# A change to a kernel

A Trainium2 kernel in raw Bass. Each change is traced through the code before it is run; then its result is given, and at the end why.

## The inputs

From the reference program:

~~~python
D_MODEL = 1024
BATCH = 1
SEQ = 512
DEPTH = 1
GDN_HEADS = 8
GDN_HEAD_DIM = 128
GDN_WIDTH = GDN_HEADS * GDN_HEAD_DIM
SSD_HEADS = 16
SSD_HEAD_DIM = 64
SSD_WIDTH = SSD_HEADS * SSD_HEAD_DIM
SSD_GROUPS = 2
SSD_STATE = 128
BC_WIDTH = SSD_GROUPS * SSD_STATE
MIX_WIDTH = GDN_WIDTH + SSD_WIDTH
CONV_K = 7
CHUNK = 64
N_EXPERTS = 16
EXPERT_FF = 512
EC_FACTOR = 2
EPS = 1e-6
DT_MIN = 1e-3
DT_MAX = 0.1
CONV_CH = 3 * GDN_WIDTH + SSD_WIDTH + 2 * BC_WIDTH
GATE_CH = GDN_WIDTH + SSD_WIDTH
SCALAR_CH = 4 * GDN_HEADS + 2 * SSD_HEADS
PROJ_OUT = CONV_CH + GATE_CH + SCALAR_CH
F32 = jnp.float32
DEPTH_2 = 2
HEAD_DIM = 64
MLA_HEADS = 6
MLA_NOPE = 64
MLA_ROPE = 32
MLA_V = 64
MLA_Q_LORA = 256
MLA_KV_LORA = 128
NSA_HEADS = 6
NSA_KV_HEADS = 2
NSA_GROUP = NSA_HEADS // NSA_KV_HEADS
NSA_BRANCHES = 3
CMP_LEN = 32
CMP_STRIDE = 16
CMP_HIDDEN = 128
SEL_LEN = 64
SEL_TOPK = 16
WINDOW = 512
SB_HEADS = 4
D_MIX = MLA_HEADS * MLA_V + NSA_HEADS * HEAD_DIM + SB_HEADS * HEAD_DIM
def setup_inputs(seed=0):
    out = dict(first_inputs(seed))
    for name, value in second_inputs(seed + 1).items():
        if name != "x":
            out[name + "_2"] = value
    return out
def setup_inputs(seed=0):
    import zlib
    import numpy as np
    out = dict(_drawn_inputs(seed))
    spreads = {}
    factors = {'conv_b': 3.464,
     'gdn_norm_w': 4.628,
     'ssd_D': 6.873,
     'ssd_norm_w': 3.528,
     'norm2_w': 3.378,
     'ffn1_norm_2': 4.707,
     'mix_norm_2': 4.656,
     'mla_q_norm_2': 8.0,
     'mla_kv_norm_2': 8.0,
     'nsa_gate_bias_2': 5.224,
     'nsa_cmp_pos_k_2': 8.0,
     'ffn2_norm_2': 5.405,
     'final_norm_2': 8.184,
     'nsa_cmp_pos_v_2': 4.308}
    for name, (base, spread) in spreads.items():
        noise = np.random.default_rng([zlib.crc32(name.encode()), seed]).standard_normal(out[name].shape)
        drawn = base * np.exp(spread * noise) if base else spread * noise
        out[name] = __import__('jax').numpy.asarray(drawn.astype(out[name].dtype))
    for name, factor in factors.items():
        out[name] = (out[name] * factor).astype(out[name].dtype)
    return out
~~~

## The kernel

This version passes the check below. Parts that the changes do not touch are left out, as marked.

~~~python
from contextlib import ExitStack, contextmanager
import concourse.bass as bass
import numpy as np
# ... lines 4 to 9 stand in the diff
AX = mybir.AxisListType.X
P = 128
T = 512
D = 1024
KD = D // P
NT = T // P
SLAB = 2048
# ... lines 17 to 40 left out
def stage(nc, m, name):
    with nc.Block(name) as block:
        yield block, Sems(m.signals)
    nc.all_engine_barrier(sems_to_clear=range(m.signals[0].num, m.signals[-1].num + 1))
class Chain:
    def __init__(self, eng, sem):
        self.eng, self.sem, self.n = eng, sem, 0
# ... lines 48 to 58 left out
def tok(t):
    return slice(t * P, (t + 1) * P)
# ... lines 61 to 64 left out
        ins = pe.matmul(out, weights(k), moving(k), start=(k == 0), stop=(k == n - 1))
    return ins
def columns(m, i, half, width=P):
    w = m.ring[:, i % SLOTS, :].rearrange("p (k n) -> p k n", k=KD)
    return lambda k: w[:, k, half * P:half * P + width]
def norm_stage(nc, m, name, src, gain, dst, tiles=KD, width=D):
    with stage(nc, m, name) as (block, sem):
        squared, summed, rooted, mean, chain = sem(5)
# ... lines 73 to 83 left out
        def _(pe):
            for k in range(tiles):
                pe.wait_ge(squared, k + 1)
                pe.matmul(m.ps[:, 0, :], m.ones, sq[:, k % 2, :], start=(k == 0),
                          stop=(k == tiles - 1)).then_inc(summed, 1)
# ... lines 89 to 100 left out
        def sb(what, *shape, dt=F32R):
            return ctx.enter_context(nc.sbuf_tensor(f"{name}_{what}", [P, *shape], dt))
# ... lines 103 to 256 left out
        def sb(what, *shape):
            return ctx.enter_context(nc.sbuf_tensor(f"{name}_{what}", [P, *shape], F32R))
# ... lines 259 to 264 left out
            def _(sp):
                for i in range(n_slabs):
                    if i >= SLOTS:
                        sp.wait_ge(split, 2 * (i - SLOTS + 1))
                    sp.dma_start(m.ring[:, i % SLOTS, :], slabs[first + i]).then_inc(landed[i % SLOTS], 16)
# ... lines 270 to 317 left out
        half = rot // 2
# ... lines 319 to 348 left out
    bias, a_log = cut(m.work, 768, 64), cut(m.work, 832, 48)
# ... lines 350 to 353 left out
        loaded, projected, act_in, act_out, chain, summed = sem(6)
        @block.sync
        def _(sp):
            sp.dma_start(w, io["w_scal"]).then_inc(loaded, 16)
            sp.dma_start(bias, io["scal_bias"].partition_broadcast(P)).then_inc(loaded, 16)
            sp.dma_start(a_log, io["scal_a_log"].partition_broadcast(P)).then_inc(loaded, 16)
# ... lines 360 to 396 left out
            link(dve.scalar_tensor_tensor(flat["step"], soft, 0.0, tmp, ALU.max, ALU.add))
# ... lines 398 to 425 left out
    tiles = n_conv + n_gate
# ... lines 427 to 438 left out
        def _(pool):
            for dst, src in copies:
                pool.tensor_copy(dst, src)
# ... lines 442 to 470 left out
    gate = cut(w, 6 * T, 2, T)
    at = [8 * T]
# ... lines 473 to 482 left out
    upto, after = (m.upto_f, m.upto_b), (m.after_f, m.after_b)
# ... lines 484 to 487 left out
        squared, summed, shifted, rooted, chain = sem(5)
# ... lines 489 to 498 left out
        def _(pe):
            for n in range(4):
                pe.wait_ge(squared, n + 1)
                pe.matmul(m.ps[:, n, :], m.ones, sq[:, n, :, :].rearrange("p t i -> p (t i)"), start=True,
                          stop=True).then_inc(summed, 1)
# ... lines 504 to 519 left out
        turned, laid, rowed, chain, freed, decays, decayed = sem(7)
# ... lines 521 to 554 left out
                dve.tensor_tensor(v_in[:, i, :, :], by_chunk(2 + hh), wide(cur["beta"][:, :, d, hh]),
                                  ALU.mult).then_inc(freed, 1)
# ... lines 557 to 568 left out
        def _(act):
            for i in range(4):
                for half, dst in ((0, q_dec), (1, dec)):
                    act.wait_ge(decays, 2 * i + half + 1)
                    act.activation(dst[:, i, :, :].rearrange("p t i -> p (t i)"), m.ps[:, 2 * i + half, :],
                                   ACT.Exp).then_inc(decayed, 1)
    with stage(nc, m, "gdn_scores") as (block, sem):
        scored, chain = sem(2)
# ... lines 577 to 595 left out
        def _(pool):
            for piece in (x, xt):
                for i in range(4):
                    pool.tensor_copy(piece[:, i, :, :], m.ident.unsqueeze(1).to_broadcast([P, NT, P]))
    with stage(nc, m, "gdn_inverse") as (block, sem):
        first, copied, filled, updated = sem(4)
# ... lines 602 to 623 left out
        def _(act):
            for l in range(levels):
                for i in range(4):
                    act.wait_ge(first, 4 * l + i + 1)
                    act.activation(xp[:, i, :, :].rearrange("p t i -> p (t i)"), m.ps[:, 2 * i, :], ACT.Copy)\
                        .then_inc(copied, 1)
# ... lines 630 to 644 left out
        ub, ob, sb = (4, 7), (5, 0), (6, 1)
# ... lines 646 to 721 left out
        added, squared, summed, shifted, rooted, chain = sem(6)
        both = [o[:, hh, :, :].rearrange("p t i -> p (t i)") for hh in range(2)]
# ... lines 724 to 733 left out
        def _(pe):
            for hh in range(2):
                pe.wait_ge(squared, hh + 1)
                pe.matmul(m.ps[:, hh, :], m.ones, back[hh], start=True, stop=True).then_inc(summed, 1)
# ... lines 738 to 754 left out
    c, gate = cut(w, 0, 6, T), cut(w, 6 * T, 4, T)
    at = [10 * T]
# ... lines 757 to 765 left out
    c_dec, score = cut(m.ring_flat, 0, 8, T), cut(m.ring_flat, 8 * T, 8, T)
    gu = cut(m.norm_tmp, 0, 2, NT, P)
    cur = m.cur_ssd
    upto, after = (m.upto_f, m.upto_b), (m.after_f, m.after_b)
# ... lines 770 to 776 left out
        turned, crossed = sem(2)
# ... lines 778 to 787 left out
        def _(act):
            act.wait_ge(turned, 1)
            act.activation(b_tok.rearrange("p t i -> p (t i)"), m.ps[:, 0, :], ACT.Copy)
# ... lines 791 to 805 left out
        fresh, chain = sem(2)
# ... lines 807 to 830 left out
        laid, decays, decayed, scored, y_done, chain, y_read = sem(7)
# ... lines 832 to 902 left out
        squared, summed, mean, rooted, chain = sem(5)
# ... lines 904 to 906 left out
        def _(act):
            for i in range(4):
                act.activation(sq[:, i, :], y[:, i, :], ACT.Square).then_inc(squared, 1)
            act.wait_ge(mean, 1)
            act.activation(rstd, rstd, ACT.Sqrt).then_inc(rooted, 1)
        @block.tensor
        def _(pe):
            for i in range(4):
                pe.wait_ge(squared, i + 1)
                ins = pe.matmul(m.ps[:, 0, :], m.ones, sq[:, i, :], start=(i == 0), stop=(i == 3))
            ins.then_inc(summed, 1)
# ... lines 918 to 934 left out
    peak, total = cut(w, small + 256, NT), cut(w, small + 260, NT)
# ... lines 936 to 940 left out
        loaded, logits, exped, shifted, normed, turned, placed, back, chain = sem(9)
        @block.sync
        def _(sp):
            sp.dma_start(router, io["w_router"]).then_inc(loaded, 16)
# ... lines 945 to 960 left out
        def _(act):
            act.wait_ge(shifted, 1)
            act.activation(affinity, affinity, ACT.Exp).then_inc(exped, 1)
# ... lines 964 to 987 left out
        turned, copied, picked, weighted, gathered, put_done, freed, put_read = sem(8)
# ... lines 989 to 1127 left out
        done, chain = sem(2)
        @block.tensor
        def _(pe):
            for k in range(KD):
                product(pe, m.ps[:, k, :], lambda pair: y[:, pair, tok(k)], lambda pair: put[:, pair, :],
                        NE // 2).then_inc(done, 1)
        @block.vector
        def _(dve):
            for k in range(KD):
                dve.wait_ge(done, k + 1)
                dve.tensor_tensor(m.resid[:, k, :], m.ps[:, k, :], m.resid[:, k, :], ALU.add)
MLA_H, NSA_H, SB_H = 6, 6, 4
HD = 64
NOPE, ROPE = 64, 32
QK = NOPE + ROPE
NCMP = T // 16 - 1
CMP_LEN = 32
GATES = 3 * NSA_H
C_Q, C_KV, K_PE, N_Q, N_KC, N_KS, N_KW, N_VC, S_Q, S_K, TILES2 = 0, 2, 3, 4, 7, 8, 9, 10, 11, 13, 15
V_SEL, V_WIN, V_SB = 0, 2 * HD, 4 * HD
@contextmanager
def mixer2_memory(nc, m):
    with ExitStack() as ctx:
        def sb(what, *shape):
            return ctx.enter_context(nc.sbuf_tensor(f"mix2_{what}", [P, *shape], F32))
# ... lines 1153 to 1158 left out
        b.v = sb("values", NT, T)[:, :, :]
        b.gates = sb("gates", NT, GATES)[:, :, :]
# ... lines 1161 to 1184 stand in the diff
    with ExitStack() as ctx:
        def sb(what, *shape):
            return ctx.enter_context(nc.sbuf_tensor(f"project_{what}", [P, *shape], F32R))
        x_hi, x_lo = sb("x_hi", KD, T), sb("x_lo", KD, T)
        w_hi, w_lo = sb("w_hi", 2, SLAB), sb("w_lo", 2, SLAB)
        with stage(nc, m, "mix_project") as (block, sem):
            landed = sem(2)
            x_hi_done, x_done, hi_done, split, projected, read_v, read_a = sem(7)
            @block.sync
            def _(sp):
                for i in range(n_slabs):
                    if i >= 2:
                        sp.wait_ge(split, i - 1)
                    sp.dma_start(m.ring[:, i % 2, :], slabs[i]).then_inc(landed[i % 2], 16)
            @block.tensor
            def _(pe):
# ... lines 1201 to 1204 left out
                for n in range(TILES2 + 1):
                    i, at = n // 2, n % 2 * P
# ... lines 1207 to 1229 left out
            def _(act):
                def hi_part(i):
# ... lines 1232 to 1234 left out
                    act.activation(w_hi[:, i % 2, :], m.ring[:, i % 2, :], ACT.Copy).then_inc(hi_done, 1)
                hi_part(0)
                for k in range(KD):
                    act.activation(x_hi[:, k, :], x[:, k, :], ACT.Copy).then_inc(x_hi_done, 1)
                hi_part(1)
                for i in range(n_slabs - 2):
# ... lines 1241 to 1247 stand in the diff
                for t in (1, 3):
                    act.wait_ge(projected, TILES2 + 2 + t)
                    act.activation(b.v[:, t, :], m.ps[:, 4 + t, :], ACT.Copy)
            @block.vector
            def _(dve):
                def lo_part(i):
                    dve.wait_ge(hi_done, i + 1)
                    dve.tensor_tensor(w_lo[:, i % 2, :], m.ring[:, i % 2, :], w_hi[:, i % 2, :].bitcast(F32),
                                      ALU.subtract).then_inc(split, 1)
                lo_part(0)
                for k in range(KD):
                    dve.wait_ge(x_hi_done, k + 1)
                    dve.tensor_tensor(x_lo[:, k, :], x[:, k, :], x_hi[:, k, :].bitcast(F32), ALU.subtract)\
                        .then_inc(x_done, 1)
                lo_part(1)
# ... lines 1263 to 1269 stand in the diff
                                  m.gate_bias.unsqueeze(1).to_broadcast([P, NT, GATES]), ALU.add)\
                    .then_inc(read_v, 1)
# ... lines 1272 to 1274 left out
def rope_stage(nc, m, name, tiles, tmp, after=None):
    with stage(nc, m, name) as (block, sem):
        turned, read, scaled, chain, done, swapped = sem(6)
        @block.tensor
        def _(pe):
            for n, (x, turn, _, _) in enumerate(tiles):
                if n >= 4:
                    pe.wait_ge(read, n - 3)
                rows = x.shape[0]
                pe.matmul(m.ps[0:rows, n % 4, :], turn[0:rows, 0:rows], x, start=True, stop=True)\
                    .then_inc(turned, 1)
        @block.gpsimd
        def _(pool):
            for n, (x, _, cos, _) in enumerate(tiles):
                pool.wait_ge(turned, n + 1)
                pool.tensor_tensor(x, x, cos[0:x.shape[0]], ALU.mult).then_inc(scaled, 1)
        @block.vector
        def _(dve):
            for n, (x, _, _, sin) in enumerate(tiles):
                rows = x.shape[0]
# ... lines 1295 to 1302 left out
            def _(sp):
                sp.wait_ge(done, len(tiles))
                for dst, src in after:
                    sp.dma_start(dst, src).then_inc(swapped, 16)
                sp.wait_ge(swapped, 16 * len(after))
def mla_project(nc, m, b, slabs):
    with stage(nc, m, "mla_project") as (block, sem):
        ring = m.ring[:, 0, :]
        landed, projected, read_v, read_a = sem(4)
# ... lines 1312 to 1314 left out
        def _(sp):
            sp.dma_start(m.ring[:, 0, :], slabs[10]).then_inc(landed, 16)
        @block.tensor
        def _(pe):
            pe.wait_ge(landed, 16)
            for n in range(2 * MLA_H):
                h = n // 2
                if n >= 4:
                    pe.wait_ge(read_a if n % 2 else read_v, (n - 4) // 2 + 1)
# ... lines 1324 to 1330 left out
            for t in range(NT):
                pe.matmul(m.ps[:, 4 + t, 0:MLA_H * HD].rearrange("p (h n) -> p h n", h=MLA_H),
                          b.f[:, C_KV, tok(t)], w_kv[:, :, NOPE:], start=True, stop=True)\
                    .then_inc(projected, 1)
        @block.vector
# ... lines 1336 to 1342 stand in the diff
        @block.scalar
        def _(act):
            for h in range(MLA_H):
                act.wait_ge(projected, 2 * h + 2)
                act.activation(b.k[0:NOPE, h, :], m.ps[0:NOPE, (2 * h + 1) % 4, :], ACT.Copy).then_inc(read_a, 1)
        @block.gpsimd
        def _(pool):
            for h in range(MLA_H):
                pool.tensor_copy(b.k[NOPE:QK, h, :], b.f[NOPE:QK, K_PE, :])
def compress(nc, m, b, slabs):
    with stage(nc, m, "compress") as (block, sem):
        landed = sem(4)
        blocks_in, hidden_done, cleared, cubed, tanhed, ready, small_done, chain = sem(8)
        @block.sync
        def _(sp):
            for i in range(4):
                sp.dma_start(m.ring[:, i, :], slabs[11 + i]).then_inc(landed[i], 16)
        @block.gpsimd
        def _(pool):
            for n in range(2):
                for g in range(2):
                    pool.memset(b.blocks[g * HD:(g + 1) * HD, n, :, (1 - g) * NCMP:(2 - g) * NCMP], 0.0)\
                        .then_inc(cleared, 1)
        @block.vector
        def _(dve):
            link = Chain(dve, chain)
            for n, (tile, pos) in enumerate(((N_KC, "pos_k"), (N_VC, "pos_v"))):
                x = b.f[:, tile, :].rearrange("p (n l) -> p l n", l=16)
                for g in range(2):
                    rows, at = slice(g * HD, (g + 1) * HD), slice(g * NCMP, (g + 1) * NCMP)
# ... lines 1373 to 1390 left out
        def _(act):
            act.wait_ge(cubed, 1)
            act.activation(b.tmp, b.tmp, ACT.Tanh, scale=0.7978845608028654).then_inc(tanhed, 1)
        @block.tensor
        def _(pe):
# ... lines 1396 to 1407 left out
            for g in range(2):
                for base in (0, HD):
                    pe.matmul(m.ps[base:base + HD, 4, g * NCMP:(g + 1) * NCMP], b.col["w2_k"], hid[:, g, :],
                              start=True, stop=True)
# ... lines 1412 to 1502 stand in the diff
            def marked(ins):
                nonlocal steps
# ... lines 1505 to 1554 stand in the diff
    n_units = len(units)
    span = lambda t: slice(t * P, T)
# ... lines 1557 to 1559 left out
    beta = lambda e, t: piece(1, e, t)
    rem = lambda e, t: piece(2, e, t)
    bank = lambda e, t: m.ps[:, NT * e + t, span(t)]
    with stage(nc, m, f"sticks_{pair}") as (block, sem):
        scored, absed, logged, rem_done, suffixed, added, exped, masked, summed, chain, scaled, mins = sem(12)
        @block.tensor
        def _(pe):
            for e, t in units:
                rows = slice(e * HD, (e + 1) * HD)
                q, k = b.f[rows, S_Q + pair, span(t)], b.f[rows, S_K + pair, tok(t)]
                pe.matmul(bank(e, t), k, q, start=True, stop=True).then_inc(scored, 1)
            for e in range(2):
                pe.wait_ge(rem_done, NT * (e + 1))
                for t in range(NT):
                    ins = pe.matmul(bank(e, t), m.after_f, rem(e, t), start=True, stop=(t == NT - 1))
                    for later in range(t + 1, NT):
                        ins = pe.matmul(m.ps[:, NT * e + t, span(later)], m.ones, rem(e, later), start=False,
                                        stop=(later == NT - 1))
                    ins.then_inc(suffixed, 1)
# ... lines 1579 to 1590 stand in the diff
                act.wait_ge(scored, n + 1)
                act.activation(rem(e, t), bank(e, t), ACT.Copy, scale=scale).then_inc(scaled, 1)
            for n, (e, t) in enumerate(units):
                act.wait_ge(scaled, n + 1)
                act.activation(soft(e, t), rem(e, t), ACT.Abs).then_inc(absed, 1)
            for n, (e, t) in enumerate(units):
                act.wait_ge(absed, n + 1)
                act.activation(soft(e, t), soft(e, t), ACT.Exp, scale=-1.0).then_inc(absed, 1)
            for n, (e, t) in enumerate(units):
                act.wait_ge(absed, n_units + n + 1)
                act.activation(soft(e, t), soft(e, t), ACT.Ln, bias=1.0).then_inc(logged, 1)
            for n, (e, t) in enumerate(units):
                act.wait_ge(added, n + 1)
                act.activation(beta(e, t), beta(e, t), ACT.Exp).then_inc(exped, 1)
        @block.vector
        def _(dve):
            link = Chain(dve, chain)
            for n, (e, t) in enumerate(units):
                dve.wait_ge(scaled, n + 1)
                dve.tensor_scalar(beta(e, t), rem(e, t), 0.0, None, ALU.min).then_inc(mins, 1)
# ... lines 1611 to 1617 left out
            for n, (e, t) in enumerate(units):
                dve.wait_ge(suffixed, n + 1)
                dve.tensor_tensor(beta(e, t), beta(e, t), bank(e, t), ALU.add).then_inc(added, 1)
            for n, (e, t) in enumerate(units):
# ... lines 1622 to 1651 stand in the diff
        x = m.ring[:, 2:4, :].rearrange("p s n -> p (s n)").rearrange("p (k t) -> p k t", k=KD)
        norm_stage(nc, m, "mix_norm", m.resid, b.col["mix"], x)
        project2(nc, m, b, slabs)
        with nc.sbuf_tensor("mix2_turned", [P, KD, T], F32) as turned:
# ... lines 1656 to 1658 left out
def heads2(nc, m, b, slabs, turned):
# ... lines 1660 to 1666 left out
    mla_project(nc, m, b, slabs)
# ... lines 1668 to 1677 stand in the diff
        @block.sync
        def _(sp):
            sp.dma_start(m.layer_cols, io["layer_cols"][l]).then_inc(loaded, 16)
            sp.dma_start(m.gate_bias, io["gate_bias"][l].partition_broadcast(P)).then_inc(loaded, 16)
            sp.wait_ge(loaded, 32)
# ... lines 1683 to 1685 left out
def memory(nc, ctx):
    m = Buffers()
    def sb(name, *shape, dt=F32):
        return ctx.enter_context(nc.sbuf_tensor(name + "_sb", [P, *shape], dt))
    m.signals = [ctx.enter_context(nc.semaphore(f"signal_{i}")) for i in range(24)]
    m.ps = ctx.enter_context(nc.psum_tensor("psum", [P, 8, T], F32))
    m.resid = sb("resid", KD, T)
    floats, _ = constants()
    m.const = sb("const", sum(v.shape[1] for v in floats.values()))
    at = 0
    view = {}
    for n, v in floats.items():
        view[n] = m.const[:, at:at + v.shape[1]]
        at += v.shape[1]
    m.ident, m.ones, m.causal = view["ident"], view["ones"], view["causal"]
    m.upto_f, m.after_f, m.upto_b, m.after_b = (view[n] for n in ("upto_f", "after_f", "upto_b", "after_b"))
# ... lines 1702 to 1707 stand in the diff
        m.gains[n] = m.gain_buf[:, at:at + width]
        at += width
    m.layer_cols = sb("layer_cols", LAYER_WIDTH)[:, :]
    m.gate_bias = sb("gate_bias", GATES)[:, :]
    m.col, at = {}, 0
    for n, width in LAYER_COLS:
# ... lines 1714 to 1717 left out
def mixer_memory(nc, m, name, first=False):
    with ExitStack() as ctx:
        def sb(what, *shape, dt=F32):
            return ctx.enter_context(nc.sbuf_tensor(f"{name}_{what}", [P, *shape], dt))
# ... lines 1722 to 1744 left out
def work_memory(nc, m, name, width=41 * T):
# ... lines 1746 to 1751 left out
def column_slabs(w, width=256):
# ... lines 1753 to 1755 left out
def row_slabs(w, rows=2):
# ... lines 1757 to 1762 left out
    gate, z = 4608 + np.arange(D), 4608 + D + np.arange(D)
# ... lines 1764 to 1766 left out
    two = lambda x, g: x[g * 256:(g + 1) * 256]
# ... lines 1768 to 1807 left out
    both = np.stack([gate.reshape(k, P, FT, P), up.reshape(k, P, FT, P)], 3)
# ... lines 1809 to 1814 left out
        part = dict(zip(("c_q", "c_kv", "k_pe", "q", "kc", "vc", "ks", "vs", "kw", "vw", "gate", "sq", "sk", "sv"),
                        np.split(w, np.cumsum([256, 128, 32, 384, 128, 128, 128, 128, 128, 128, 18, 256, 256]), 1)))
        k_pe = np.concatenate([z(D, NOPE), part["k_pe"], z(D, P - QK)], 1)
        gate = np.concatenate([part["gate"], z(D, P - GATES)], 1)
        tiles = np.concatenate([part["c_q"], part["c_kv"], k_pe, part["q"], part["kc"], part["ks"], part["kw"],
                                part["vc"], part["sq"], part["sk"], gate], 1)
# ... lines 1821 to 1823 left out
        mla = np.concatenate([uq, a["mla_w_ukv_2"][l], z(P, SLAB - 1920)], 1)[None]
# ... lines 1825 to 1845 left out
def start_stage(nc, m, io):
    x = cut(m.work, 0, NT, D)
    mask_in = cut(m.work, NT * D, m.masks.shape[1])
    with stage(nc, m, "start") as (block, sem):
        x_in, const_in, turned, turned_b = sem(4)
# ... lines 1851 to 1858 left out
        def _(pe):
            pe.wait_ge(const_in, 48)
            pe.wait_ge(x_in, 16)
            for k in range(KD):
                for t in range(NT):
                    ins = pe.transpose(m.ps[:, k, tok(t)], x[:, t, tok(k)], m.ident)
                ins.then_inc(turned, 1)
        @block.gpsimd
# ... lines 1867 to 1872 stand in the diff
                dve.wait_ge(turned, k + 1)
                dve.tensor_copy(m.resid[:, k, :], m.ps[:, k, :])
        @block.scalar
        def _(act):
            for k in range(1, KD, 2):
                act.wait_ge(turned, k + 1)
                act.activation(m.resid[:, k, :], m.ps[:, k, :], ACT.Copy)
def end_stage(nc, m, out):
    by_token = cut(m.work, 0, NT, D)
    with stage(nc, m, "end") as (block, sem):
        turned, copied_v, copied_a, stored = sem(4)
        @block.tensor
        def _(pe):
            for n in range(2 * NT):
                t, half = divmod(n, 2)
                for k in range(4):
                    ins = pe.transpose(m.ps[:, n, tok(k)], m.resid[:, 4 * half + k, tok(t)], m.ident)
                ins.then_inc(turned, 1)
        @block.vector
        def _(dve):
            for t in range(NT):
                dve.wait_ge(turned, 2 * t + 1)
                dve.tensor_copy(by_token[:, t, 0:T], m.ps[:, 2 * t, :]).then_inc(copied_v, 1)
        @block.scalar
        def _(act):
            for t in range(NT):
                act.wait_ge(turned, 2 * t + 2)
                act.activation(by_token[:, t, T:D], m.ps[:, 2 * t + 1, :], ACT.Copy).then_inc(copied_a, 1)
# ... lines 1901 to 1943 left out
~~~

## The check

Each version is built for the chip and then run in the instruction-level simulator with its race detector on. The run must end, and the outputs must be finite and agree with the reference within bounds. A version can fail by a data race, a semaphore race, a deadlock, NaN or inf, wrong values, a read of memory that it has not written, or a refusal by the build. The simulator fills memory that was never written with NaN and refuses most reads of bytes that still belong to an earlier tile.

## Change 1, to the kernel above

~~~diff
--- before.py
+++ after.py
@@ -4,6 +4,7 @@
 from concourse import mybir
 F32 = mybir.dt.float32
 F32R = mybir.dt.float32r
+BF16 = mybir.dt.bfloat16
 U8 = mybir.dt.uint8
 ALU = mybir.AluOpType
 ACT = mybir.ActivationFunctionType
@@ -1161,24 +1162,26 @@
         yield b
 @contextmanager
 def heads_memory(nc, m, b):
-    with nc.sbuf_tensor("mix2_heads_out", [P, NT * D + 4096], F32) as o, \
+    with nc.sbuf_tensor("mix2_probs", [P, 8192], F32) as o, \
             nc.sbuf_tensor("mix2_work", [P, 10752], F32) as w:
         b.swapped = cut(w, 0, 2, T)
-        b.prob_t = cut(w, 1024, 2, T)
         b.stats = cut(w, 2048, 8, 4)
         b.kc, b.vc = cut(w, 2080, 2, 32), cut(w, 2144, 2, HD)
         b.hidden, b.tmp = cut(w, 2272, 4 * NCMP), cut(w, 2400, 4 * NCMP)
         b.q, b.k, b.v_mla = cut(w, 2560, MLA_H, T), cut(w, 5632, MLA_H, T), cut(w, 8704, NT, MLA_H * HD)
         b.sb = [[cut(w, at, NT, T) for at in (2560, 4608, 6656)],
                 [cut(b.projected, 0, NT, T), cut(b.projected, 2048, NT, T), cut(w, 8704, NT, T)]]
-        b.o = cut(o, 0, NT, D)
+        b.prob, b.prob_t = cut(o, 0, 2, 10 * P), cut(o, 2560, 2, 10 * P)
+        b.cmp_prob, b.cmp_t = cut(o, 5120, NSA_H * NT, NCMP), cut(o, 5888, 2, T)
+        b.cmp_stats = cut(o, 6912, 2, NSA_H * NT)
         b.blocks = cut(o, 4096, 2, CMP_LEN, 2 * NCMP)
         b.turn_tmp = cut(o, 6144, 2, T)
-        b.prob = cut(o, 4096, 4, T)
         yield
 LAYER_COLS = (("ffn1", KD), ("mix", KD), ("ffn2", KD), ("q_norm", 2), ("kv_norm", 1), ("pos_k", CMP_LEN),
               ("pos_v", CMP_LEN), ("w2_k", HD), ("w2_v", HD))
 LAYER_WIDTH = sum(w for _, w in LAYER_COLS)
+def tile_scale(n):
+    return HD ** -0.5 if N_Q <= n < N_KC else 1.0
 def project2(nc, m, b, slabs):
     n_slabs = 10
     x = m.ring[:, 2:4, :].rearrange("p s n -> p (s n)").rearrange("p (k t) -> p k t", k=KD)
@@ -1241,7 +1244,7 @@
                     n = 2 * i + 1
                     if n < TILES2:
                         act.wait_ge(projected, n + 1)
-                        act.activation(b.f[:, n, :], m.ps[:, n % 4, :], ACT.Copy).then_inc(read_a, 1)
+                        act.activation(b.f[:, n, :], m.ps[:, n % 4, :], ACT.Copy, scale=tile_scale(n)).then_inc(read_a, 1)
                     hi_part(i + 2)
                 act.wait_ge(read_v, 9)
                 act.activation(b.gates, b.gates, ACT.Sigmoid)
@@ -1263,7 +1266,8 @@
                 for i in range(n_slabs - 2):
                     n = 2 * i
                     dve.wait_ge(projected, n + 1)
-                    dve.tensor_copy(b.f[:, n, :], m.ps[:, n % 4, :]).then_inc(read_v, 1)
+                    dve.tensor_scalar(b.f[:, n, :], m.ps[:, n % 4, :], tile_scale(n), None, ALU.mult)\
+                        .then_inc(read_v, 1)
                     lo_part(i + 2)
                 dve.wait_ge(projected, TILES2 + 1)
                 dve.tensor_tensor(b.gates, m.ps[:, 3, 0:NT * GATES].rearrange("p (t n) -> p t n", t=NT),
@@ -1336,7 +1340,8 @@
         def _(dve):
             for h in range(MLA_H):
                 dve.wait_ge(projected, 2 * h + 1)
-                dve.tensor_copy(b.q[0:QK, h, :], m.ps[0:QK, 2 * h % 4, :]).then_inc(read_v, 1)
+                dve.tensor_scalar(b.q[0:QK, h, :], m.ps[0:QK, 2 * h % 4, :], QK ** -0.5, None, ALU.mult)\
+                    .then_inc(read_v, 1)
             for t in range(NT):
                 dve.wait_ge(projected, 2 * MLA_H + t + 1)
                 dve.tensor_copy(b.v_mla[:, t, :], m.ps[:, 4 + t, 0:MLA_H * HD])
@@ -1412,91 +1417,162 @@
                 ins = pe.matmul(m.ps[0:NCMP, 5, g * HD:(g + 1) * HD], hid[:, 2 + g, :], b.col["w2_v"],
                                 start=True, stop=True)
             ins.then_inc(small_done, 1)
-def attention_items(m, b):
-    items = []
-    for h in range(MLA_H):
-        for i in range(NT):
-            items.append(dict(
-                q=b.q[0:QK, h, tok(i)], k=b.k[0:QK, h, 0:(i + 1) * P], width=(i + 1) * P,
-                v=[b.v_mla[:, t, h * HD:(h + 1) * HD] for t in range(i + 1)], mask=(i * P, m.causal),
-                scale=QK ** -0.5, out=b.o[:, i, h * HD:(h + 1) * HD], gate=None, first=True))
-    for h in range(NSA_H):
+def attention_units():
+    mla = [("mla", h) for h in range(MLA_H)]
+    return mla + [(kind, h) for h in range(NSA_H) for kind in ("sel", "win")]
+LAST_FIRST = (3, 2, 1, 0)
+FILLS = (((3, (3,)), (2, (3, 2))), ((1, (3, 2, 1)),), ((0, (3, 2, 1, 0)),))
+def attention(nc, m, b, dst):
+    units = attention_units()
+    n_units, half = len(units), NSA_H // 2
+    prob_at = {3: 0, 2: T, 1: T + 3 * P, 0: T + 5 * P}
+    fill_at, fill_width = (0, 3 * P, 6 * P), (3 * P, 3 * P, T)
+    cmp_units = {6 + 2 * h: h for h in range(NSA_H)}
+    def operands(u):
+        kind, h = units[u]
+        if kind == "mla":
+            return b.q[0:QK, h, :], b.k[0:QK, h, :], lambda t: b.v_mla[:, t, h * HD:(h + 1) * HD]
         g, rows = h // 3, slice(h % 2 * HD, h % 2 * HD + HD)
-        for i in range(NT):
-            q = b.f[rows, N_Q + h // 2, tok(i)]
-            out = b.o[:, i, (MLA_H + h) * HD:(MLA_H + h + 1) * HD]
-            gate = lambda n: b.gates[:, i, 3 * h + n:3 * h + n + 1]
-            items.append(dict(
-                q=q, k=b.kc[rows, g, 0:NCMP], width=NCMP, v=[b.vc[0:NCMP, g, :]],
-                mask=(0, m.cmp_mask.rearrange("p (t c) -> p t c", t=NT)[:, i, 0:NCMP]), scale=HD ** -0.5,
-                out=out, gate=gate(0), first=True))
-            for n, tile, v in ((1, N_KS, V_SEL), (2, N_KW, V_WIN)):
-                src = b.f[rows, tile, :] if g == h % 2 else b.swapped[rows, tile - N_KS, :]
-                items.append(dict(
-                    q=q, k=src[:, 0:(i + 1) * P], width=(i + 1) * P,
-                    v=[b.v[:, t, v + g * HD:v + (g + 1) * HD] for t in range(i + 1)], mask=(i * P, m.causal),
-                    scale=HD ** -0.5, out=out, gate=gate(n), first=False))
-    return items
-def attention(nc, m, b):
-    items = attention_items(m, b)
+        tile, v = (N_KS, V_SEL) if kind == "sel" else (N_KW, V_WIN)
+        k = b.f[rows, tile, :] if g == h % 2 else b.swapped[rows, tile - N_KS, :]
+        return b.f[rows, N_Q + h // 2, :], k, lambda t: b.v[:, t, v + g * HD:v + (g + 1) * HD]
+    def place(u):
+        kind, h = units[u]
+        head = h if kind == "mla" else MLA_H + h
+        return head // 2, slice(head % 2 * HD, head % 2 * HD + HD)
+    def keys_of(t):
+        return slice(t * P, T)
+    def fills_before(u):
+        return 3 * u + sum(c < u for c in cmp_units)
     with stage(nc, m, "attention") as (block, sem):
-        scored, maxed, exped, turned, copied, summed, out_done, chain = sem(8)
-        n_items = len(items)
-        @block.tensor
-        def _(pe):
-            for step in range(n_items + 3):
-                n = step
-                if n < n_items:
-                    it = items[n]
-                    if n >= 4:
-                        pe.wait_ge(exped, n - 3)
-                    pe.matmul(m.ps[:, n % 4, 0:it["width"]], it["q"], it["k"], start=True, stop=True)\
-                        .then_inc(scored, 1)
-                n = step - 2
-                if 0 <= n < n_items:
-                    it = items[n]
-                    pe.wait_ge(exped, n + 1)
-                    if n >= 2:
-                        pe.wait_ge(copied, n - 1)
-                    for t in range(len(it["v"])):
-                        keys = min(P, it["width"] - t * P)
-                        ins = pe.transpose(m.ps[0:keys, 4 + n % 2, tok(t)],
-                                           b.prob[:, n % 4, t * P:t * P + keys], m.ident)
-                    ins.then_inc(turned, 1)
-                n = step - 3
-                if 0 <= n < n_items:
-                    it = items[n]
-                    pe.wait_ge(copied, n + 1)
-                    if n >= 2:
-                        pe.wait_ge(out_done, n - 1)
-                    for t, v in enumerate(it["v"]):
-                        keys = min(P, it["width"] - t * P)
-                        ins = pe.matmul(m.ps[:, 6 + n % 2, 0:HD], b.prob_t[0:keys, n % 2, tok(t)], v,
-                                        start=(t == 0), stop=(t == len(it["v"]) - 1))
-                    ins.then_inc(summed, 1)
+        scored, maxed, exped, scaled, turned, copied, summed, read = sem(8)
+        cmp_scored, cmp_masked, cmp_shifted, cmp_exped, cmp_ready, chain = sem(6)
+        @block.tensor
+        def _(pe):
+            fills = 0
+            def score(u, i):
+                q, k, _ = operands(u)
+                if u:
+                    pe.wait_ge(exped, 4 * u + LAST_FIRST.index(i) - 3)
+                pe.matmul(m.ps[:, i, 0:(i + 1) * P], q[:, tok(i)], k[:, 0:(i + 1) * P], start=True, stop=False)
+            def hide(i):
+                pe.matmul(m.ps[:, i, tok(i)], m.ident_bf, m.causal_bf, start=False, stop=True)\
+                    .then_inc(scored, 1)
+            def fill(u, a):
+                nonlocal fills
+                bank, at = 4 + fills % 2, 0
+                for t, items in FILLS[a]:
+                    for i in sorted(items):
+                        pe.wait_ge(scaled, 4 * u + LAST_FIRST.index(i) + 1)
+                        if fills >= 2:
+                            pe.wait_ge(copied, fills - 1)
+                        ins = pe.transpose(m.ps[:, bank, at:at + P],
+                                           b.prob[:, u % 2, prob_at[i] + t * P:prob_at[i] + (t + 1) * P], m.ident)
+                        at += P
+                ins.then_inc(turned, 1)
+                fills += 1
+            def fill_compressed(h):
+                nonlocal fills
+                pe.wait_ge(copied, fills - 1)
+                pe.wait_ge(cmp_ready, h // half + 1)
+                for i in range(NT):
+                    ins = pe.transpose(m.ps[0:NCMP, 4 + fills % 2, tok(i)], b.cmp_prob[:, h * NT + i, :], m.ident)
+                ins.then_inc(turned, 1)
+                fills += 1
+            def combine(u):
+                _, _, v = operands(u)
+                pair, rows = place(u)
+                kind, h = units[u]
+                out = m.ps[rows, 6 + pair % 2, :]
+                first = kind != "win"
+                if first and pair >= 2:
+                    pe.wait_ge(read, pair - 1)
+                pe.wait_ge(copied, fills)
+                if u in cmp_units:
+                    pe.matmul(out, b.vc[0:NCMP, h // 3, :], b.cmp_t[0:NCMP, h % 2, :], start=True, stop=False)
+                    first = False
+                for a, t, off in ((2, 0, 0), (1, 1, 0), (0, 2, P), (0, 3, 0)):
+                    width = T - t * P
+                    ins = pe.matmul(out[:, keys_of(t)], v(t),
+                                    b.prob_t[:, u % 2, fill_at[a] + off:fill_at[a] + off + width],
+                                    start=first and t == 0, stop=t == 3 and kind != "sel")
+                ins.then_inc(summed, 1)
+            for u in range(n_units + 1):
+                if u:
+                    fill(u - 1, 0)
+                if u < n_units:
+                    score(u, 3)
+                    hide(3)
+                if u:
+                    fill(u - 1, 1)
+                if u < n_units:
+                    score(u, 2)
+                    hide(2)
+                if u:
+                    fill(u - 1, 2)
+                    if u - 1 in cmp_units:
+                        fill_compressed(cmp_units[u - 1])
+                if u < n_units:
+                    score(u, 1)
+                    score(u, 0)
+                    hide(1)
+                    hide(0)
+                if u < 2:
+                    if u:
+                        pe.wait_ge(cmp_masked, 1)
+                    for h in range(half * u, half * u + half):
+                        rows = slice(h % 2 * HD, h % 2 * HD + HD)
+                        for i in range(NT):
+                            at = ((h - half * u) * NT + i) * NCMP
+                            ins = pe.matmul(m.ps[:, 7, at:at + NCMP], b.f[rows, N_Q + h // 2, tok(i)],
+                                            b.kc[rows, h // 3, 0:NCMP], start=True, stop=True)
+                    ins.then_inc(cmp_scored, 1)
+                if u:
+                    if u == 3:
+                        pe.wait_ge(cmp_masked, 2)
+                    combine(u - 1)
         @block.scalar
         def _(act):
-            for step in range(n_items + 2):
-                n = step
-                if n < n_items:
-                    it = items[n]
-                    act.wait_ge(maxed, n + 1)
-                    if n >= 4:
-                        act.wait_ge(turned, n - 3)
-                    if n >= 8:
-                        act.wait_ge(out_done, n - 7)
-                    act.activation(b.prob[:, n % 4, 0:it["width"]], m.ps[:, n % 4, 0:it["width"]], ACT.Exp,
-                                   bias=b.stats[:, n % 8, 0:1], scale=it["scale"],
-                                   accum_out=b.stats[:, n % 8, 1:2]).then_inc(exped, 1)
-                n = step - 2
-                if 0 <= n < n_items:
-                    it = items[n]
-                    act.wait_ge(turned, n + 1)
-                    if n >= 2:
-                        act.wait_ge(summed, n - 1)
-                    rows, width = min(P, it["width"]), P * len(it["v"])
-                    act.activation(b.prob_t[0:rows, n % 2, 0:width], m.ps[0:rows, 4 + n % 2, 0:width],
-                                   ACT.Copy).then_inc(copied, 1)
+            fills = 0
+            def copy(u, a):
+                nonlocal fills
+                act.wait_ge(turned, fills + 1)
+                if u >= 2:
+                    act.wait_ge(summed, u - 1)
+                act.activation(b.prob_t[:, u % 2, fill_at[a]:fill_at[a] + fill_width[a]],
+                               m.ps[:, 4 + fills % 2, 0:fill_width[a]], ACT.Copy).then_inc(copied, 1)
+                fills += 1
+            def copy_compressed(h):
+                nonlocal fills
+                act.wait_ge(turned, fills + 1)
+                act.activation(b.cmp_t[0:NCMP, h % 2, :], m.ps[0:NCMP, 4 + fills % 2, :], ACT.Copy)\
+                    .then_inc(copied, 1)
+                fills += 1
+            def exp(u, i):
+                n, width = 4 * u + LAST_FIRST.index(i), (i + 1) * P
+                act.wait_ge(maxed, n + 1)
+                if u >= 2:
+                    act.wait_ge(turned, fills_before(u - 1))
+                act.activation(b.prob[:, u % 2, prob_at[i]:prob_at[i] + width], m.ps[:, i, 0:width], ACT.Exp,
+                               bias=b.stats[:, n % 8, 0:1], accum_out=b.stats[:, n % 8, 1:2])\
+                    .then_inc(exped, 1)
+            for u in range(n_units + 1):
+                if u:
+                    copy(u - 1, 0)
+                    copy(u - 1, 1)
+                if u < n_units:
+                    exp(u, 3)
+                if u:
+                    copy(u - 1, 2)
+                    if u - 1 in cmp_units:
+                        copy_compressed(cmp_units[u - 1])
+                if u < n_units:
+                    for i in (2, 1, 0):
+                        exp(u, i)
+                if u in (1, 2):
+                    act.wait_ge(cmp_shifted, u)
+                    part = b.cmp_prob[:, (u - 1) * half * NT:u * half * NT, :]
+                    act.activation(part, part, ACT.Exp).then_inc(cmp_exped, 1)
         @block.vector
         def _(dve):
             steps = 0
@@ -1505,50 +1581,79 @@
                 ins.then_inc(chain, 1)
                 steps += 1
                 return steps
-            first_gates = b.gates.rearrange("p t (h n) -> p t h n", n=3)[:, :, :, 0]
-            gates_done = marked(dve.tensor_tensor(first_gates, first_gates, m.cmp_any.unsqueeze(2)
-                                                  .to_broadcast([P, NT, NSA_H]), ALU.mult))
-            dve.wait_ge(chain, gates_done)
-            for n in range(n_items + 3):
-                it = items[n] if n < n_items else None
-                old = items[n - 3] if n >= 3 else None
-                stats, old_stats = b.stats[:, n % 8, :], b.stats[:, (n - 3) % 8, :]
-                if it:
-                    at, mask = it["mask"]
-                    s = m.ps[:, n % 4, at:at + mask.shape[1]]
-                    dve.wait_ge(scored, n + 1)
-                    mask_done = marked(dve.tensor_tensor(s, s, mask, ALU.add))
-                if old:
-                    dve.wait_ge(exped, n - 2)
-                    by_done = marked(dve.reciprocal(old_stats[:, 3:4], old_stats[:, 1:2]))
-                if it:
-                    dve.wait_ge(chain, mask_done)
-                    if n >= 8:
-                        dve.wait_ge(exped, n - 7)
-                    max_done = marked(dve.tensor_reduce(stats[:, 2:3], m.ps[:, n % 4, 0:it["width"]], AX,
-                                                        ALU.max))
-                if old:
-                    dve.wait_ge(chain, by_done)
-                    if not old["first"]:
-                        by_done = marked(dve.tensor_tensor(old_stats[:, 3:4], old_stats[:, 3:4], old["gate"],
-                                                           ALU.mult))
-                if it:
-                    dve.wait_ge(chain, max_done)
-                    dve.tensor_scalar(stats[:, 0:1], stats[:, 2:3], -it["scale"], None, ALU.mult)\
-                        .then_inc(maxed, 1)
-                if old:
-                    dve.wait_ge(chain, by_done)
-                    dve.wait_ge(summed, n - 2)
-                    src, by = m.ps[:, 6 + (n - 3) % 2, 0:HD], old_stats[:, 3:4]
-                    if not old["first"]:
-                        dve.wait_ge(out_done, n - 3)
-                        ins = dve.scalar_tensor_tensor(old["out"], src, by, old["out"], ALU.mult, ALU.add)
-                    elif old["gate"] is not None:
-                        ins = dve.tensor_scalar(old["out"], src, by, old["gate"], ALU.mult, ALU.mult)
-                    else:
-                        ins = dve.tensor_scalar(old["out"], src, by, None, ALU.mult)
-                    ins.then_inc(out_done, 1)
-def stick_breaking(nc, m, b, pair):
+            def reduce(n):
+                i = LAST_FIRST[n % 4]
+                dve.wait_ge(scored, n + 1)
+                dve.tensor_reduce(b.stats[:, n % 8, 0:1], m.ps[:, i, 0:(i + 1) * P], AX, ALU.max, negate=True)\
+                    .then_inc(maxed, 1)
+            def invert(n):
+                dve.wait_ge(exped, n + 1)
+                return marked(dve.reciprocal(b.stats[:, n % 8, 3:4], b.stats[:, n % 8, 1:2]))
+            def normalize(n, inverted_at):
+                u, i = n // 4, LAST_FIRST[n % 4]
+                kind, h = units[u]
+                p = b.prob[:, u % 2, prob_at[i]:prob_at[i] + (i + 1) * P]
+                by = b.stats[:, n % 8, 3:4]
+                dve.wait_ge(chain, inverted_at)
+                if kind == "mla":
+                    ins = dve.tensor_scalar(p, p, by, None, ALU.mult)
+                else:
+                    at = 3 * h + (1 if kind == "sel" else 2)
+                    ins = dve.tensor_scalar(p, p, by, b.gates[:, i, at:at + 1], ALU.mult, ALU.mult)
+                ins.then_inc(scaled, 1)
+            def compressed(part):
+                rows = half * NT
+                p = b.cmp_prob[:, part * rows:(part + 1) * rows, :]
+                peak = b.cmp_stats[:, 0, part * rows:(part + 1) * rows]
+                dve.wait_ge(cmp_scored, part + 1)
+                mask = m.cmp_mask.rearrange("p (t c) -> p t c", t=NT)[:, :, 0:NCMP]
+                for h in range(half):
+                    at = h * NT * NCMP
+                    ins = dve.tensor_tensor(p[:, h * NT:(h + 1) * NT, :],
+                                            m.ps[:, 7, at:at + NT * NCMP].rearrange("p (t n) -> p t n", t=NT),
+                                            mask, ALU.add)
+                    masked_at = marked(ins)
+                dve.wait_ge(chain, masked_at)
+                dve.tensor_reduce(peak, p, AX, ALU.max).then_inc(cmp_masked, 1)
+                dve.wait_ge(cmp_masked, part + 1)
+                dve.tensor_tensor(p, p, peak.unsqueeze(2).to_broadcast([P, rows, NCMP]), ALU.subtract)\
+                    .then_inc(cmp_shifted, 1)
+            def compressed_scale(part):
+                rows = half * NT
+                p = b.cmp_prob[:, part * rows:(part + 1) * rows, :]
+                total = b.cmp_stats[:, 1, part * rows:(part + 1) * rows]
+                dve.wait_ge(cmp_exped, part + 1)
+                at = marked(dve.tensor_reduce(total, p, AX, ALU.add))
+                dve.wait_ge(chain, at)
+                at = marked(dve.reciprocal(total, total))
+                dve.wait_ge(chain, at)
+                gate = b.gates.rearrange("p t (h n) -> p h t n", n=3)[:, part * half:(part + 1) * half, :, 0]
+                at = marked(dve.tensor_tensor(total.rearrange("p (h t) -> p h t", t=NT),
+                                              total.rearrange("p (h t) -> p h t", t=NT), gate, ALU.mult))
+                dve.wait_ge(chain, at)
+                dve.tensor_tensor(p, p, total.unsqueeze(2).to_broadcast([P, rows, NCMP]), ALU.mult)\
+                    .then_inc(cmp_ready, 1)
+            def store(pair, done):
+                dve.wait_ge(summed, done)
+                dve.tensor_copy(dst[:, pair, :], m.ps[:, 6 + pair % 2, :]).then_inc(read, 1)
+            gates = b.gates.rearrange("p t (h n) -> p t h n", n=3)[:, :, :, 0]
+            marked(dve.tensor_tensor(gates, gates, m.cmp_any.unsqueeze(2).to_broadcast([P, NT, NSA_H]), ALU.mult))
+            stored = 0
+            for n in range(4 * n_units + 2):
+                if n >= 2:
+                    normalize(n - 2, invert(n - 2))
+                if n < 4 * n_units:
+                    reduce(n)
+                if n in (3, 7):
+                    compressed(n // 4)
+                if n in (9, 13):
+                    compressed_scale((n - 9) // 4)
+                u = n // 4
+                if n % 4 == 3 and u >= 2 and place(u - 2)[0] != place(u - 1)[0]:
+                    store(stored, u - 1)
+                    stored += 1
+            store(stored, n_units)
+def stick_breaking(nc, m, b, pair, dst):
     scale = HD ** -0.5
     strict = m.after_b
     units = [(e, t) for e in range(2) for t in range(NT)]
@@ -1579,12 +1684,11 @@
             for e in range(2):
                 h = 2 * pair + e
                 pe.wait_ge(masked, NT * (e + 1))
-                for i in range(NT):
-                    for t in range(i + 1):
-                        ins = pe.matmul(m.ps[:, NT * e, i * HD:(i + 1) * HD], b.sb[e][1][:, t, tok(i)],
-                                        b.v[:, t, V_SB + h * HD:V_SB + (h + 1) * HD], start=(t == 0),
-                                        stop=(t == i))
-                ins.then_inc(summed, 1)
+                for t in range(NT):
+                    ins = pe.matmul(m.ps[e * HD:(e + 1) * HD, 0, span(t)],
+                                    b.v[:, t, V_SB + h * HD:V_SB + (h + 1) * HD], beta(e, t), start=(t == 0),
+                                    stop=(t == NT - 1))
+            ins.then_inc(summed, 1)
         @block.scalar
         def _(act):
             for n, (e, t) in enumerate(units):
@@ -1622,30 +1726,8 @@
                 dve.wait_ge(exped, n + 1)
                 own = b.sb[e][1][:, t, tok(t)]
                 dve.tensor_tensor(own, own, strict, ALU.mult).then_inc(masked, 1)
-            for e in range(2):
-                dve.wait_ge(summed, e + 1)
-                at = (MLA_H + NSA_H + 2 * pair + e) * HD
-                dve.tensor_copy(b.o[:, :, at:at + HD],
-                                m.ps[:, NT * e, 0:NT * HD].rearrange("p (t n) -> p t n", t=NT))
-def turn_stage(nc, m, name, src, dst):
-    with stage(nc, m, name) as (block, sem):
-        turned = sem()
-        @block.tensor
-        def _(pe):
-            for k in range(KD):
-                for t in range(NT):
-                    ins = pe.transpose(m.ps[:, k, tok(t)], src[:, t, tok(k)], m.ident)
-                ins.then_inc(turned, 1)
-        @block.vector
-        def _(dve):
-            for k in range(0, KD, 2):
-                dve.wait_ge(turned, k + 1)
-                dve.tensor_copy(dst[:, k, :], m.ps[:, k, :])
-        @block.scalar
-        def _(act):
-            for k in range(1, KD, 2):
-                act.wait_ge(turned, k + 1)
-                act.activation(dst[:, k, :], m.ps[:, k, :], ACT.Copy)
+            dve.wait_ge(summed, 1)
+            dve.tensor_copy(dst[:, (MLA_H + NSA_H) // 2 + pair, :], m.ps[:, 0, :])
 def mixer2(nc, m, io, l):
     slabs = io["w_mix2"][l]
     with mixer2_memory(nc, m) as b:
@@ -1668,10 +1750,9 @@
     rope_stage(nc, m, "rope_q", [(b.q[0:QK, h, :], m.turn_mla, m.cos_mla, m.sin_mla) for h in range(MLA_H)],
                b.turn_tmp)
     compress(nc, m, b, slabs)
-    attention(nc, m, b)
+    attention(nc, m, b, turned)
     for pair in range(SB_H // 2):
-        stick_breaking(nc, m, b, pair)
-    turn_stage(nc, m, "turn_out", b.o, turned)
+        stick_breaking(nc, m, b, pair, turned)
 def layer(nc, m, io, l):
     with stage(nc, m, "layer_in") as (block, sem):
         loaded = sem()
@@ -1702,6 +1783,8 @@
     m.turn_mla, m.cos_mla, m.sin_mla = view["turn_mla"], view["cos_mla"], view["sin_mla"]
     m.turn_nsa, m.cos_nsa, m.sin_nsa = view["turn_nsa"], view["cos_nsa"], view["sin_nsa"]
     m.cmp_mask, m.cmp_any, m.slot = view["cmp_mask"], view["cmp_any"], view["slot"]
+    m.half_buf = sb("const_bf", 2, P, dt=BF16)
+    m.ident_bf, m.causal_bf = m.half_buf[:, 0, :], m.half_buf[:, 1, :]
     m.gain_buf = sb("gains", GAIN_WIDTH)
     m.gains, at = {}, 0
     for n, width in GAINS:
@@ -1867,6 +1950,8 @@
         def _(pool):
             pool.wait_ge(const_in, 48)
             pool.tensor_copy(m.masks[:, :], mask_in)
+            pool.tensor_copy(m.ident_bf, m.ident)
+            pool.tensor_copy(m.causal_bf, m.causal)
         @block.vector
         def _(dve):
             for k in range(0, KD, 2):
~~~

### Trace

1. Hunks in order.
 - `BF16` added.
 - `heads_memory`: tensor `o` keeps 8192 floats; `b.o` goes; `prob`, `prob_t`, `cmp_prob`, `cmp_t`, `cmp_stats` are placed in it.
 - `tile_scale` in `project2` (act and dve), and `QK ** -0.5` on `b.q` in `mla_project`.
 - `attention`: per-head units; banks 0-3 scores, 4-5 transposes, 6-7 outputs, 7 also compressed scores; 14 semaphores.
 - `stick_breaking`: output transposed in bank 0, `summed` once, written to `dst`.
 - `turn_stage` removed; `half_buf` bf16 added, filled in `start`.

2. Layout in `o`: prob 0-2560, prob_t 2560-5120, cmp_prob 5120 + 24*31 = 5864, cmp_t 5888-6912, cmp_stats 6912-6960. `blocks` 4096 + 3968 = 8064 and `turn_tmp` overlap these, but they belong to `compress` and rope stages, and `stage` ends in `all_engine_barrier`. `half_buf` adds 512 bytes per partition; the total cannot be formed from the printed lines.

3. Scaling. Tiles 4, 5, 6 are the NSA queries (N_Q=4, N_KC=7); dve takes 4 and 6, act takes 5. Rope is linear, so the scale survives. Each MLA query gets its scale over all 96 rows. Both Exp calls drop `scale`. Stick tiles 11-14 keep 1.0 and their own scale. No factor is lost or doubled.

4. Mask by matmul. `hide(i)` computes ident.T @ causal = causal[q, k] onto `tok(i)`, the columns the old add used. The score has `start=True` on bank i, so the bits are set and `hide` adds. Both operands are bf16 and the output is fp32. Are they written first? Pool writes both after `const_in` 48, the count PE uses before reading `m.ident`, and the stage barrier follows. Causal's value is left out; a finite mask stays finite.

5. Score bank reuse: `score(u,i)` waits `exped` 4u+idx-3, which is exp(u-1,i). For u=1, i=3: 1; u=17, i=0: 68. The max reduction precedes that exp through `maxed`. Closed by that wait.

6. Prob slots. Items start at 0, 512, 896, 1152, ending at 1280. exp(u) waits `turned >= fills_before(u-1)`: u=2 gives 3, u=8 gives 3*7+1 = 22, exactly the fills of units up to u-2. Those transposes waited `scaled`, so normalization of the old slot is done too.

7. Fills. FILLS[0] packs (t3,i3),(t2,i2),(t2,i3); FILLS[1] packs t1 with i1-3; FILLS[2] packs t0 with i0-3. Widths 384, 384, 512 match `fill_width`. `combine` takes t0 at 768, t1 at 384, t2 at 0+128 with width 256, t3 at 0 with width 128. Query ranges match `keys_of`. Fill f uses bank 4+f%2 and waits `copied` f-1, the copy of f-2. For act, copy(u) waits `summed` u-1, freeing prob_t of u-2. `cmp_t[h%2]` repeats four units later, covered by that same earlier wait.

8. Is there a cycle between engines? At PE loop u, fill(u-1,0) needs normalize(4u-3), done in dve trip 4u-1 before that trip's reduce. fill(u-1,1) needs normalize(4u-2), at trip 4u before its reduce. fill(u-1,2) needs normalize(4u-1), at trip 4u+1, after reduce(4u), whose scores came from `hide(3)` already issued. Act order copy0, copy1, exp 3, copy2, exps 2-0 needs only those. No cycle in the steady loop.

9. Compressed part. PE writes 3*4*31 = 372 columns of bank 7 at u=0 and, after `cmp_masked` 1, at u=1. Dve handles part 0 at n=3 and part 1 at n=7, both before the scales at n=9 and 13. Act exps come at the end of u=1 and 2, needing maxed 8 and 12, from reduces 7 and 11, before the waits on `cmp_exped`. fill_compressed(0) is at u=7 and (3) at u=13, long after. The first pair using bank 7 as output is pair 1, combine(2) at u=3, which waits `cmp_masked` 2. Closed.

10. Does bank 7 collide inside TensorE? Heads alternate K rows 0-63 and 64-127 into the same bank back to back. The Trainium skill's PSUM page warns that different row tiles must not access one bank at once, and says that such writes raise a collision on the chip. No instruction waits between h=0's last matmul and h=1's first. TensorE's page says MATMULs start and complete in program order, which orders the values but does not exclude overlap. This is a hardware hazard; whether the simulator's detector models two row tiles of one engine is not shown. It stays open as the main risk.

11. Output banks. Units 0,1 make pair 0, 2,3 pair 1, 4,5 pair 2, 6-9 pair 3, 10-13 pair 4, 14-17 pair 5. Two heads share a bank on rows 0-63 and 64-127, different quadrants, so each `start=True` clears only its own. For sel the compressed matmul starts, sel adds, win adds and stops. Stores occur at u=3,5,7,11,15 with done 2,4,6,10,14, then 18. `combine` of pair p waits `read` p-1: pair 2 at u=5 needs store 0 (u=3), pair 5 at u=15 needs store 3 (u=11). Each store waits only for combine(u-2), issued at PE trip u-1. Dst slots 0-5 are filled.

12. Dve hazards. `invert` is followed by a chain wait before `normalize`; compressed steps wait chain or `cmp_masked`. The gate product's mark is chain 1, and later waits have larger counts, so column 0 is ready before `compressed_scale`. Columns 1 and 2 are untouched by it. Stats slots repeat after 8: reduce(n) needs scored, which follows exped n-3; invert(n+8) waits on exp(n+8), which followed the fills that needed `scaled` of n. Closed. `normalize` has one tensor input and two fp32 pointers, legal.

13. Fully masked compressed rows: peak subtraction gives 0 with a finite mask, sum is at least 1, and `cmp_any` multiplies the gate as before. The diagonal is never masked entirely for the causal units.

14. Sticks. Output goes to bank 0, rows e*64. PE waits `masked` 4; dve masks only after all eight adds that read banks, so bank 0 is free. `beta(e,t)` by key with v as weights gives [64, queries] over span(t); t=0 starts over the full width. `summed` is incremented once and awaited at 1. Dst slots 6 and 7 complete the eight. `piece` is left out, but bank adds use the same span.

15. Remaining operands: `negate=True` in tensor_reduce is the one new argument; the Trainium skill does not say anything against it. 14 signals fit in 24. Every printed use of `b.o` has been removed; lines 1656-1658 are left out.

16. Weighing: bank and slot reuse close by counts. The riskiest new access is bank 7, shared by compressed scores and pair 1; `pe.wait_ge(cmp_masked, 2)` closes the cross-engine side, and the row-tile overlap of step 10 remains as a hardware doubt only. No printed line yields a failure on every schedule, so the forecast is that the version passes.

Verdict before the run: it passes the check (chance of passing: 74 in 100).

### Result

The version failed with a data race.

~~~text
PsumBankConflict: PSUM bank conflict (core 0): PE WRITE(psum) and the earlier PE WRITE(psum) both use PSUM bank 7, partitions 0-31, and nothing orders them: the earlier instruction is PE instruction #6792 and engine PE is only synchronized with PE instructions through #6780. PSUM collision: two Tensor Engine matmuls from different row tiles (stationary operands at SBUF partitions 0 and 64, tiling mode 64x128) write the same PSUM bank quadrant (partitions 0-127 and 0-127) without ordering. The PE array runs different row tiles of one tiling mode concurrently; on trn2 this is NRT error 1004 (PSUM_COLLISION) at 4 or more fp32 columns per matmul and silently wrong sums at 1-2 columns.
Prior Instruction I-7046 :  PE Matmult out=[dt.float32@psum_set+3677:[[4096, 128], [1, 31]]] in=[dt.float32@mix2_work_set+2080:[[10752, 64], [1, 31]], dt.float32@mix2_projected_set+2432:[[7680, 64], [1, 128]]] start_tensor_calc=True stop_tensor_calc=True tile_size=(64, 128) tile_position=(0, 0) 
Current Instruction I-7047 :  PE Matmult out=[dt.float32@psum_set+3708:[[4096, 128], [1, 31]]] in=[dt.float32@mix2_work_set+690208:[[10752, 64], [1, 31]], dt.float32@mix2_projected_set+493568:[[7680, 64], [1, 128]]] start_tensor_calc=True stop_tensor_calc=True tile_size=(64, 128) tile_position=(64, 0) 
~~~

## Trying a fix

Step 10 found it: I-7046 is `h` = 0, `i` = 3 (3677 = 7·512 + 93), tile (0, 0); I-7047 is `h` = 1, `i` = 0 (column 124), tile (64, 0). The repair gives each row half its own bank and holds `combine` off bank 6.

~~~diff
--- before.py
+++ after.py
@@ -1525,9 +1525,9 @@
                         for i in range(NT):
                             at = ((h - half * u) * NT + i) * NCMP
-                            ins = pe.matmul(m.ps[:, 7, at:at + NCMP], b.f[rows, N_Q + h // 2, tok(i)],
+                            ins = pe.matmul(m.ps[:, 7 - h % 2, at:at + NCMP], b.f[rows, N_Q + h // 2, tok(i)],
                                             b.kc[rows, h // 3, 0:NCMP], start=True, stop=True)
                     ins.then_inc(cmp_scored, 1)
                 if u:
-                    if u == 3:
+                    if u == 1:
                         pe.wait_ge(cmp_masked, 2)
                     combine(u - 1)
@@ -1609,7 +1609,7 @@
                 mask = m.cmp_mask.rearrange("p (t c) -> p t c", t=NT)[:, :, 0:NCMP]
                 for h in range(half):
-                    at = h * NT * NCMP
+                    at, bank = h * NT * NCMP, 7 - (part * half + h) % 2
                     ins = dve.tensor_tensor(p[:, h * NT:(h + 1) * NT, :],
-                                            m.ps[:, 7, at:at + NT * NCMP].rearrange("p (t n) -> p t n", t=NT),
+                                            m.ps[:, bank, at:at + NT * NCMP].rearrange("p (t n) -> p t n", t=NT),
                                             mask, ALU.add)
                     masked_at = marked(ins)
~~~

Even heads now write bank 7 and odd heads bank 6, and `cmp_masked` 1 separates the two parts. `combine(0)` waits for `cmp_masked` 2; vector trip 7 needs only scores, fills and exponentials issued before it, so no cycle appears. Scores of NSA units reuse banks after `exped`. The remaining risk is a hidden fault later: `hide` follows a 64-row score in one bank under a different tiling mode, and the bf16 mask's value is not printed. Chance of passing: 77 in 100.

The patched version passed the check.

The pass confirms the cure on the checked schedule; the patched version was not run on a chip. The split makes the moved wait necessary: pair 0's output is in bank 6, which now holds the odd heads' scores until the vector engine has read them, so `combine(0)` waits for `cmp_masked` 2. `combine(2)` into bank 7 comes after that wait on the same engine. The bank split and the moved wait were tested only together.

## Why change 1 failed

The deciding rule is in the message and on the Trainium skill's PSUM page: different row tiles must not access one bank at the same time, and software must order them. Disjoint columns do not help, because the collision is per bank and quadrant.

Before the change, `n % 4` put consecutive scores in different banks, and `pe.wait_ge(exped, n - 3)` preceded each reuse.

The fault is real on the chip too: the page measured error 1004 at four or more fp32 columns per matmul.

The trace in hindsight. Step 10 named the head pair and the missing wait. It then left the point open because "whether the simulator's detector models two row tiles of one engine is not shown". Step 16 reduced it to "a hardware doubt only" and forecast a pass.

That was the wrong weighing. The check runs with a race detector. The PSUM page states the row-tile rule outright, with a measured error, and the code breaks it in both trips: heads 0, 1, 2 and then 3, 4, 5 alternate rows. Program order of matmuls was rightly judged insufficient, so nothing printed closed the suspicion.

Step 9's "Closed" covered only the waits between PE and dve on bank 7, not one matmul against the next. Step 16's "No printed line yields a failure on every schedule" is false: on no schedule does a wait stand between the score matmuls of heads 0 and 1. The counts of steps 6, 7 and 11 hold on a recount, and the patched version keeps those lines.

To carry over. When a change packs several small-K matmuls into one PSUM bank, list the SBUF start partition of each operand; writers from different row tiles of one tiling mode whose outputs share a quadrant of that bank need a wait that follows the earlier one's completion or an explicit drain between them, or separate banks, even when their columns are disjoint.
